# A change to a kernel

A Trainium2 kernel in raw Bass. Each change is traced through the code before it is run; then its result is given, and at the end why.

## The inputs

From the reference program:

~~~python
D_MODEL = 1024
BATCH = 1
SEQ = 2048
DEPTH = 1
DEC_BATCH = 8
DEC_SEQ = 4
PAST_LEN = 16384
PAGE_SIZE = 128
M_HEADS = 4
M_QK_DIM = 64
M_V_DIM = 128
M_WIDTH = M_HEADS * M_V_DIM
M_CHUNK = 128
FORGET_BIAS = 3.0
A_HEADS = 8
A_KV_HEADS = 2
A_GROUP = A_HEADS // A_KV_HEADS
A_HEAD_DIM = 64
A_WIDTH = A_HEADS * A_HEAD_DIM
WINDOW = 128
ROPE_THETA = 10000.0
D_FF = 2816
CONV_W = 3
EPS = 1e-6
SPLIT_SIZES = (M_HEADS * M_QK_DIM, M_HEADS * M_QK_DIM, M_WIDTH, M_WIDTH, M_HEADS, M_HEADS,
               A_WIDTH, A_KV_HEADS * A_HEAD_DIM, A_KV_HEADS * A_HEAD_DIM, 2 * D_MODEL)
D_IN_PROJ = sum(SPLIT_SIZES)
kernel_name = "hybrid_mlstm_swa_convffn_step"
F32 = jnp.float32
_drawn_inputs = setup_inputs
def setup_inputs(seed: int = 0) -> dict:
    key = jax.random.key(seed)
    ks = jax.random.split(key, 24)
    nrm = jax.random.normal
    D = D_MODEL
    return {
        "x_prompt": nrm(ks[0], (BATCH, SEQ, D), F32),
        "x_sample": nrm(ks[1], (DEC_BATCH, DEC_SEQ, D), F32),
        "state_mlstm_C": 0.5 * nrm(ks[2], (DEPTH, DEC_BATCH, M_HEADS, M_QK_DIM, M_V_DIM), F32),
        "state_mlstm_n": 0.5 * nrm(ks[3], (DEPTH, DEC_BATCH, M_HEADS, M_QK_DIM), F32),
        "state_mlstm_m": nrm(ks[4], (DEPTH, DEC_BATCH, M_HEADS), F32),
        "cache_swa_k": nrm(ks[5], (DEPTH, DEC_BATCH, WINDOW, A_KV_HEADS, A_HEAD_DIM), F32),
        "cache_swa_v": nrm(ks[6], (DEPTH, DEC_BATCH, WINDOW, A_KV_HEADS, A_HEAD_DIM), F32),
        "state_ffn_conv": nrm(ks[7], (DEPTH, DEC_BATCH, CONV_W - 1, 2 * D_FF), F32),
        "g_mix": 1.0 + 0.05 * nrm(ks[8], (DEPTH, D), F32),
        "w_in": nrm(ks[9], (DEPTH, D, D_IN_PROJ), F32) * D ** -0.5,
        "b_igate": 0.1 * nrm(ks[10], (DEPTH, M_HEADS), F32),
        "b_fgate": FORGET_BIAS + 0.5 * nrm(ks[11], (DEPTH, M_HEADS), F32),
        "g_mhead": 1.0 + 0.05 * nrm(ks[12], (DEPTH, M_HEADS, M_V_DIM), F32),
        "a_sinks": 0.5 * nrm(ks[13], (DEPTH, A_KV_HEADS, A_GROUP), F32),
        "w_a": nrm(ks[14], (DEPTH, M_WIDTH, D), F32) * M_WIDTH ** -0.5,
        "w_b": nrm(ks[15], (DEPTH, A_WIDTH, D), F32) * A_WIDTH ** -0.5,
        "w_out": nrm(ks[16], (DEPTH, D, D), F32) * D ** -0.5,
        "g_ffn": 1.0 + 0.05 * nrm(ks[17], (DEPTH, D), F32),
        "w_up": nrm(ks[18], (DEPTH, D, 2 * D_FF), F32) * D ** -0.5,
        "w_conv": nrm(ks[19], (DEPTH, CONV_W, 2 * D_FF), F32) * CONV_W ** -0.5,
        "b_conv": 0.02 * nrm(ks[20], (DEPTH, 2 * D_FF), F32),
        "w_down": nrm(ks[21], (DEPTH, D_FF, D), F32) * D_FF ** -0.5,
        "g_final": 1.0 + 0.05 * nrm(ks[22], (D,), F32),
    }
def setup_inputs(seed=0):
    import zlib
    import numpy as np
    out = dict(_drawn_inputs(seed))
    spreads = {}
    factors = {'g_mhead': 3.567, 'a_sinks': 122.508, 'b_conv': 3.761}
    for name, (base, spread) in spreads.items():
        noise = np.random.default_rng([zlib.crc32(name.encode()), seed]).standard_normal(out[name].shape)
        drawn = base * np.exp(spread * noise) if base else spread * noise
        out[name] = __import__('jax').numpy.asarray(drawn.astype(out[name].dtype))
    for name, factor in factors.items():
        out[name] = (out[name] * factor).astype(out[name].dtype)
    return out
~~~

## The kernel

This version passes the check below. Parts that the changes do not touch are left out, as marked.

~~~python
from contextlib import ExitStack
import concourse.bass as bass
from concourse import mybir
F32 = mybir.dt.float32
F32R = mybir.dt.float32r
ALU = mybir.AluOpType
ACT = mybir.ActivationFunctionType
AX = mybir.AxisListType
P = 128
D = 1024
KT = D // P
SEQ = 2048
CHUNKS = SEQ // P
SEQS, STEPS = 8, 4
SAMP = SEQS * STEPS
MH, DK, DV = 4, 64, 128
DA = DV + 1
AH, KVH, HD = 8, 2, 64
AG = AH // KVH
WIN = 128
FF = 2816
FT = FF // P
# ... lines 23 to 27 left out
def constants():
# ... lines 29 to 51 left out
    at, n = {}, 0
    for k, v in parts.items():
        at[k] = (n, n + v.shape[1])
        n += v.shape[1]
    return at, np.concatenate([np.asarray(v, np.float32) for v in parts.values()], 1)
CAT, _C = constants()
ROWS = [(0, C_QK, 512), (512, C_MV, 512), (1024, C_AQ, 512), (1536, C_AK, 264)]
WROW = 1800
GROUP_A = 2
def project_phase(nc, a, scratch, ctx, ev, sb, pb):
    def wait(engine, name, count):
        if not (isinstance(count, int) and count <= 0):
            engine.wait_ge(ev(name), count)
# ... lines 65 to 69 left out
    half = sb("a_half", [P, 1])
# ... lines 71 to 75 left out
    xh = [sb(f"a_xh{i}", [P, KT, P], F32R) for i in range(2)]
    xl = [sb(f"a_xl{i}", [P, KT, P], F32R) for i in range(2)]
# ... lines 78 to 91 left out
    def _(sp):
# ... lines 93 to 97 left out
        def weights(j):
            if j >= NP:
                return
            _, c0, w = ROWS[j]
# ... lines 102 to 125 left out
    def _(pe):
# ... lines 127 to 142 left out
        for i, (n, j) in enumerate(order):
            c0, _, w = ROWS[j]
# ... lines 145 to 155 left out
    def _(act):
        def square(n):
            if n >= N:
                return
            wait(act, f"x_in{n % 2}", 16 * (n // 2 + 1))
            wait(act, "ssum_ready", n)
            act.activation(xsq[:], xt[n % 2][:], ACT.Square).then_inc(ev("xsq_ready"), 1)
        def x_high(n):
            if n >= N:
                return
            wait(act, "xn_ready", n + 1)
            wait(act, "proj", last_of(n - 2) if n > 1 else 0)
            act.activation(xh[n % 2][:], xn[n % 2][:], ACT.Copy).then_inc(ev("x_hi"), 1)
        def w_high(j):
            if j >= NP:
                return
            c0, _, w = ROWS[j]
# ... lines 173 to 181 left out
        for i, (n, j) in enumerate(order):
# ... lines 183 to 187 left out
            c0, _, w = ROWS[j]
# ... lines 189 to 193 left out
    def _(dve):
# ... lines 195 to 221 left out
        def w_low(j):
            if j >= NP:
                return
            c0, _, w = ROWS[j]
# ... lines 226 to 242 left out
    def _(pool):
# ... lines 244 to 256 left out
SPANS = 5
TB = (SEQ + SAMP) // SPANS
MO = 4
SGN = MO + 2 * KT
# ... lines 261 to 274 left out
def mixer_phase(nc, a, scratch, ctx, ev, sb, pb):
    def wait(engine, name, count):
        if not (isinstance(count, int) and count <= 0):
            engine.wait_ge(ev(name), count)
    N = CHUNKS + 1
    xns, prs, hhs, sgs = scratch["normed"], scratch["rows"], scratch["mixed"], scratch["gates"]
    cst = sb("cst", [P, _C.shape[1]])
    K = lambda name, r=P: cst[0:r, CAT[name][0]:CAT[name][1]]
    small_b = sb("small_b", [P, 8])
    sink = sb("sink", [P, AH])
    half = sb("half", [P, 4])
# ... lines 286 to 335 left out
    xh, xl = sb("gxh", [P, KT, TB], F32R), sb("gxl", [P, KT, TB], F32R)
# ... lines 337 to 357 left out
    def _(sp):
        def rows_load(n):
# ... lines 360 to 367 left out
            for dst, c0, w in ((qk[q][:], 0, 512), (va[q][:, :, 0:DV], 512, 512), (ar[q][:], 1024, 776)):
                src = prs[n - 1][:, c0:c0 + w]
                if c0 == 512:
                    src = src.rearrange("p (h d) -> p h d", h=MH)
# ... lines 372 to 392 left out
        def units(n, k):
# ... lines 394 to 472 left out
    def span_high(act, b):
        act.wait_ge(ev("gx_in"), 16 * (b + 1))
        wait(act, "gmm", SGN * b)
        for k in range(KT):
            act.activation(xh[:, k, :], xst[:, k, :], ACT.Copy).then_inc(ev("gx_hi"), 1)
    def unit_high(act, u):
# ... lines 479 to 482 left out
        act.activation(wh[u % GWS][:], raw[u % GRAWS][:], ACT.Copy).then_inc(ev("gw_hi"), 1)
# ... lines 484 to 514 left out
    def gates_dve(dve):
        dve.wait_ge(ev("gz_in"), 48)
        dve.tensor_tensor(gz[:], gz[:], bc(small_b[:, None, :], [P, N, 8]), ALU.add).then_inc(ev("gz_ready"), 1)
        dve.wait_ge(ev("gz_ready"), 1)
        z = gz[:, :, 4:8]
        dve.scalar_tensor_tensor(gn[:], z, -1.0, z, ALU.mult, ALU.min).then_inc(ev("gn_ready"), 1)
# ... lines 521 to 523 left out
        dve.tensor_tensor(gm[:], gm[:], gn[:], ALU.subtract).then_inc(ev("lf_ready"), 1)
# ... lines 525 to 527 left out
        dve.tensor_tensor(acall[:], gz[:, :, 0:4], b, ALU.subtract).then_inc(ev("acall_ready"), 1)
        dve.wait_ge(ev("ball_ready"), 1)
        dve.wait_ge(ev("acall_ready"), 1)
    def gates_act(act):
# ... lines 532 to 534 left out
        act.activation(gn[:], gn[:], ACT.Ln, bias=1.0).then_inc(ev("gl_ready"), 1)
    def gates_pe(pe):
        pe.wait_ge(ev("lf_ready"), 1)
        pe.matmul(p3[:, 0:4 * CHUNKS], K("tri"), gm[:, 0:CHUNKS, :].rearrange("p n h -> p (n h)"), start=True, stop=True)
        pe.matmul(p3[:, 4 * CHUNKS:4 * N], K("tri_s"), gm[:, CHUNKS, :], start=True, stop=True).then_inc(ev("b_done"), 1)
    def rotate(dve, n, q):
# ... lines 541 to 548 left out
        dve.tensor_tensor(s[:, :, H2:HD], r[:, :, 0:H2], bc(sin[:, :, H2:HD], [P, 10, H2]), ALU.mult).then_inc(ev("rot_done"), 1)
# ... lines 550 to 559 left out
    def mix_pe_tr(pe, n, q):
# ... lines 561 to 572 left out
        pe.transpose(P_KT, ak[q][:].rearrange("p a b -> p (a b)"), K("ident")).then_inc(ev("k_tr"), 1)
# ... lines 574 to 586 left out
    def mix_pe_last(pe, n, q, last="last"):
        wait(pe, "mx_ready", n)
        wait(pe, "kt_ready", n)
        pe.matmul(P_LAST, K(last), bm[:], start=True, stop=True).then_inc(ev("last_done"), 1)
# ... lines 591 to 691 left out
    def mix_dve_last(dve, n, q):
# ... lines 693 to 696 left out
        dve.tensor_tensor(wx[:, 4:8], m0[:], P_LAST[:, 4:8], ALU.subtract).then_inc(ev("wx_ready"), 1)
# ... lines 698 to 700 left out
        dve.tensor_tensor(m0[:], m0[:], P_LAST[:, 0:4], ALU.add).then_inc(ev("m_ready"), 1)
    def mix_dve_sm(dve, n, q, i):
# ... lines 703 to 705 left out
        dve.scalar_tensor_tensor(sm[:], p45[:].rearrange("p a (b c) -> p (a b) c", b=2), SCALE,
                                 bc(band[:, None, :], [P, AG, 256]), ALU.mult, ALU.add).then_inc(ev("sm_ready"), 1)
# ... lines 708 to 714 left out
        dve.tensor_tensor(sk[:], sink[:, AG * i:AG * i + AG], smx[:], ALU.subtract).then_inc(ev("sk_ready"), 1)
# ... lines 716 to 723 left out
    def mix_dve_isc(dve, n, q):
        wait(dve, "exo_ready", n)
        dve.tensor_scalar(isc[:], exo[:, 0:4], SCALE, None, ALU.mult).then_inc(ev("isc_ready"), 1)
    def mix_dve_h(dve, n, q):
# ... lines 728 to 734 left out
        dve.scalar_tensor_tensor(dn[:], nu[:, :, DV], -1.0, nu[:, :, DV], ALU.mult, ALU.max).then_inc(ev("dabs_ready"), 1)
# ... lines 736 to 742 left out
        dve.tensor_tensor(hn[:], nu[:, :, 0:DV], bc(rd[:, :, None], [P, MH, DV]), ALU.mult).then_inc(ev("hn_ready"), 1)
    def mix_dve_h2(dve, n, q):
        wait(dve, "hq_ready", n)
        dve.tensor_reduce(hv[:], hq[:], AX.X, ALU.add).then_inc(ev("hv1_ready"), 1)
        wait(dve, "hv1_ready", n)
        dve.tensor_scalar(hv[:], hv[:], 1.0 / DV, EPS, ALU.mult, ALU.add).then_inc(ev("hv2_ready"), 1)
    def mix_dve_h3(dve, n, q):
        wait(dve, "hr_ready", n)
        wait(dve, "hm_tr", n - 1)
        dve.tensor_tensor(hm[:], hn[:], bc(hr[:, :, None], [P, MH, DV]), ALU.mult).then_inc(ev("hm_ready"), 1)
# ... lines 753 to 764 left out
    def mix_dve_ha(dve, n, q, i):
# ... lines 766 to 768 left out
        dve.tensor_tensor(sden[:], ske[:, i, :], pv[:, :, HD], ALU.add).then_inc(ev("sden_ready"), 1)
# ... lines 770 to 773 left out
        dve.tensor_tensor(ha[:, 256 * i:256 * i + 256].rearrange("p (j d) -> p j d", j=AG), pv[:, :, 0:HD],
                          bc(srd[:, :, None], [P, AG, HD]), ALU.mult).then_inc(ev("ha_ready"), 1)
    def mix_act_tr(act, n, q):
        wait(act, "qk_tr", n)
        wait(act, "inter_done", n - 1)
        act.activation(qkt[:], p45[:, 0, :].rearrange("p (a b) -> p a b", a=4), ACT.Copy).then_inc(ev("qkt_ready"), 1)
        wait(act, "aq_tr", n)
        wait(act, "sc_done", 2 * n - 2)
        act.activation(aqt[:], p45[:, 1, :].rearrange("p (a b) -> p a b", a=4), ACT.Copy).then_inc(ev("aqt_ready"), 1)
        wait(act, "k_tr", n)
        wait(act, "sc_done", 2 * n - 2)
        act.activation(ktr[:, q, :], P_KT, ACT.Copy).then_inc(ev("kt_ready"), 1)
# ... lines 786 to 794 left out
    def mix_act_w(act, n, q):
# ... lines 796 to 801 left out
        act.activation(decp[DK:P, :], wxo[DK:P, 5:8:2], ACT.Copy).then_inc(ev("decp_ready"), 1)
# ... lines 803 to 809 left out
    def mix_act_st(act, n, q):
        wait(act, "s_tr", n)
        wait(act, "intra_done", n - 1)
        act.activation(st[:], p3[:].rearrange("p (a b) -> p a b", a=4), ACT.Copy).then_inc(ev("st_ready"), 1)
    def mix_act_hm(act, n, q):
        wait(act, "hm_tr", n)
        hh_stored(act, n - 2, q)
        act.activation(ht[q][:, 0:4, :], p3[:].rearrange("p (a b) -> p a b", a=4), ACT.Copy).then_inc(ev("hmt_ready"), 1)
# ... lines 818 to 821 left out
    def mix_pool_v(pool, n, q):
        rows_ready(pool, n)
        wait(pool, "pv_done", 2 * n - 2)
        pool.tensor_tensor(var[:, q, :, 0:HD], ar[q][:, 640:768].rearrange("p (h d) -> p h d", h=KVH), bc(K("ones")[:, 0:1, None], [P, KVH, HD]), ALU.mult).then_inc(ev("vr_ready"), 1)
    def mix_pool_kw(pool, n, q):
        wait(pool, "wxo_ready", n)
        wait(pool, "cup", n - 1)
        pool.tensor_tensor(kw[:], qk[q][:, 256:512].rearrange("p (h d) -> p h d", h=MH),
                           bc(wxo[:, 0:4, None], [P, MH, DK]), ALU.mult).then_inc(ev("kw_ready"), 1)
    def mix_pool_h1(pool, n, q):
        wait(pool, "hn_ready", n)
        wait(pool, "hv1_ready", n - 1)
        pool.tensor_tensor(hq[:], hn[:], hn[:], ALU.mult).then_inc(ev("hq_ready"), 1)
    def mix_pool_h2(pool, n, q):
        wait(pool, "hv2_ready", n)
        wait(pool, "hm_ready", n - 1)
        pool.tensor_tensor(hr[:], hv[:], half[:, 0:4], ALU.pow).then_inc(ev("hr_ready"), 1)
# ... lines 839 to 845 left out
    def samp_act_kc(act):
        act.wait_ge(ev("kc_tr"), 1)
        act.activation(kct[:], p45[:].rearrange("p a (b c) -> p (a b) c", b=4), ACT.Copy).then_inc(ev("kct_ready"), 1)
    def samp_dve_q(dve):
        wait(dve, "qkt_ready", N)
        wait(dve, "aqt_ready", N)
        wait(dve, "gx_lo", KT * SPANS)
# ... lines 853 to 871 left out
    def samp_dve_sm(dve, i):
# ... lines 873 to 885 left out
        dve.tensor_tensor(sk[R], sink[R, AG * i:AG * i + AG], smx[R], ALU.subtract).then_inc(ev("sk_ready"), 1)
# ... lines 887 to 893 left out
    def samp_dve_pt(dve, i):
        wait(dve, "p_tr", 2 * N - 1 + i)
        wait(dve, "pv_done", 2 * N - 2 + i)
        src = p45[:, 0, 0:256].rearrange("p (j s t) -> p j s t", j=AG, s=2)
# ... lines 898 to 932 left out
    def samp_pool_kw(pool):
        wait(pool, "kw_ready", N)
        wait(pool, "gx_lo", KT * SPANS)
# ... lines 936 to 961 left out
    def _(pe):
# ... lines 963 to 1014 left out
    def _(dve):
# ... lines 1016 to 1081 left out
    def _(act):
# ... lines 1083 to 1119 left out
    def _(pool):
        pool.memset(half[:], -0.5).then_inc(ev("half_ready"), 1)
# ... lines 1122 to 1139 left out
T = PT + BS * STEPS
GT, GROUPS = 6, 3
LAST = FT - GT * GROUPS
SPANS = 5
TB = (SEQ + SAMP) // SPANS
# ... lines 1145 to 1152 stand in the diff
    t0, t1 = TB * b, min(TB * b + TB, SEQ)
    out = []
    for h in range(BLOCKS):
        lo, hi = max(t0, h * PT), min(t1, h * PT + PT)
        if lo < hi:
            out.append((h, lo - h * PT, hi - h * PT, lo - t0))
# ... lines 1159 to 1197 stand in the diff
    return 2 * b + 2 if b < END else 2 * SPANS - 1
def ffn_phase(nc, a, scratch, ctx, ev, sb, pb):
    def wait(engine, name, count):
        if not (isinstance(count, int) and count <= 0):
            engine.wait_ge(ev(name), count)
    hhs, sgs = scratch["mixed"], scratch["gates"]
# ... lines 1204 to 1206 left out
    ghd = sb("f_ghd", [P, MO])
    taps = sb("f_taps", [P, FT, 8])
    cst = sb("f_cst", [P, BLOCKS, FT, 16])
    oc = sb("f_oc", [P, BLOCKS, FT, 20])
    raw = [sb(f"f_raw{i}", [P, KT * P]) for i in range(RAWS)]
# ... lines 1212 to 1226 stand in the diff
    def samp(t):
        return t[:, 2 + WEND:UW].rearrange("p (s j) -> p s j", s=SEQS)
    def shifted(b, flat, t, j):
        w = WEND if b == END else TB
        out = [(flat[:, 0:w], t[:, j:j + w])]
        if b == END:
            out.append((flat[:, WEND:TB].rearrange("p (s j) -> p s j", s=SEQS), samp(t)[:, :, j:j + STEPS]))
        return out
    def by_half(t, j):
# ... lines 1236 to 1243 stand in the diff
            if kind == "branch":
                return a["w_br"][i].rearrange("s p c -> p s c")
# ... lines 1246 to 1254 stand in the diff
            kind, b, i = PLAN[v]
            s, w = v % RAWS, tiles_of(kind, i) * P
            wait(sp, "w_lo", v - RAWS + 1)
            dst = raw[s][:, 0:w]
            if kind == "branch":
                dst = dst.rearrange("p (s c) -> p s c", s=2)
# ... lines 1261 to 1275 stand in the diff
                             a["xb"][h].rearrange("k p t -> p k t")[:, :, lo:hi]).then_inc(ev("xr_in"), 16)
        def result(b, k):
            wait(sp, "rinv_used", KT * final_at(b) + k + 1)
            for h, lo, hi, at in halves(b):
                sp.dma_start(a["o_y"][h, k][:, lo:hi], xres[b % 2][:, k, at:at + hi - lo]).then_inc(ev("y_out"), 16)
        stored = lambda b: 16 * KT * sum(len(halves(i)) for i in range(b))
        heads_in(0)
        for v in range(RAWS):
# ... lines 1284 to 1290 stand in the diff
        residual(0)
        for h in range(BLOCKS):
# ... lines 1293 to 1308 stand in the diff
            result(END, k)
        sp.wait_ge(ev("tail_ready"), 2 * FT * SPANS)
        for h in range(BLOCKS):
            sp.dma_start(a["o_conv"][1 + h].rearrange("f p c -> p f c"), oc[:, h]).then_inc(ev("oc_out"), 16)
        sp.wait_ge(ev("oc_out"), 16 * BLOCKS)
# ... lines 1314 to 1325 stand in the diff
            wait(pe, "rt_ready", n)
            pe.matmul(stp[:, 0:TB], ones[:], acc[:], start=True, stop=True).then_inc(ev("st_done"), 1)
        pe.wait_ge(ev("fones_ready"), 1)
# ... lines 1329 to 1342 stand in the diff
                product(v, q, 0, KT, mh, ml, 0)
                if i == KT - 1 and b == 0:
                    column_sum(norm1_at(0))
            elif kind == "up":
                if i == 0:
                    wait(pe, "x_lo", KT * (b + 1))
                product(v, q, 0, KT, xh, xl, 0)
# ... lines 1350 to 1360 stand in the diff
    def _(act):
        def high(v):
            if v >= len(PLAN):
                return
            s, w = v % RAWS, tiles_of(PLAN[v][0], PLAN[v][2]) * P
            wait(act, f"w_in{s}", 16 * (v // RAWS + 1))
            if v >= WS:
                wait(act, "mm_done", DONE[v - WS])
            act.activation(wh[v % WS][:, 0:w], raw[s][:, 0:w], ACT.Copy).then_inc(ev("w_hi"), 1)
        def square(n, o, b):
            wait(act, "acc_ready", KT * n + o - 1)
            act.activation(sq[o % 2][:], xres[b % 2][:, o, :], ACT.Square).then_inc(ev("sq_ready"), 1)
        def root(n):
            act.wait_ge(ev("st_done"), n + 1)
            wait(act, "rinv_used", KT * n)
            act.activation(rinv[:], stp[:, 0:TB], ACT.Sqrt, bias=eps[:], scale=1.0 / D).then_inc(ev("rt_ready"), 1)
        def outgates(b):
            wait(act, "sgm_in", 16 * (b + 1))
# ... lines 1379 to 1416 stand in the diff
            h_high(0, k)
        for v in range(WS - 1):
            high(v)
        act.wait_ge(ev("f_par"), 16 * (4 + BLOCKS))
        gates(0, 0)
        for v, (kind, b, i) in enumerate(PLAN):
            high(v + WS - 1)
            q = BANK[v]
            if kind == "branch":
                if i + 1 < KT:
                    gates(b, i + 1)
                if i:
                    mixed_high(b, i - 1)
# ... lines 1430 to 1478 stand in the diff
        def low(v):
            if v >= len(PLAN):
                return
            s, n, w = v % RAWS, v % WS, tiles_of(PLAN[v][0], PLAN[v][2]) * P
            wait(dve, "w_hi", v + 1)
            dve.tensor_tensor(wl[n][:, 0:w], raw[s][:, 0:w], wh[n][:, 0:w].bitcast(F32), ALU.subtract
                              ).then_inc(ev("w_lo"), 1)
# ... lines 1486 to 1500 stand in the diff
            dve.reciprocal(rinv[:], rinv[:]).then_inc(ev("rinv_ready"), 1)
            dve.wait_ge(ev("rinv_ready"), n + 1)
        def normed(t, src, k, g):
            return dve.scalar_tensor_tensor(t, src[:, k, :], g[:, k:k + 1], rinv[:], ALU.mult, ALU.mult
                                            ).then_inc(ev("rinv_used"), 1)
        def x_normed(b, k):
            wait(dve, "x_lo", KT * b + k - 3)
            normed(u[k // 2 % 2][k % 2][:, 0:TB], xres[b % 2], k, gffn)
# ... lines 1509 to 1512 left out
        def x_split(b, k0, k1):
            wait(dve, "tail_ready", 2 * FT * b)
            for k in range(k0, k1 + 1):
                if k < k1:
                    x_normed(b, k)
                if k > k0:
# ... lines 1519 to 1538 stand in the diff
        dve.memset(oc[:], 0.0).then_inc(ev("fones_ready"), 1)
        dve.wait_ge(ev("f_par"), 16 * (4 + BLOCKS))
        for k in range(MO):
            h_gate(0, k)
        for k in (4, 5, 6, 7, 0, 1, 2, 3):
            h_low(0, k)
        for v in range(WS - 1):
            low(v)
        residuals = 0
        for v, (kind, b, i) in enumerate(PLAN):
            low(v + WS - 1)
            q = BANK[v]
# ... lines 1551 to 1565 stand in the diff
                    dve.wait_ge(ev("xr_in"), 16 * residuals)
                wait(dve, "mm_done", DONE[v])
                dve.tensor_tensor(xres[b % 2][:, i, :], p, xres[b % 2][:, i, :], ALU.add).then_inc(ev(f"ps_read{q % PSB}"), 1)
                if b == 0 and i == KT - 1:
# ... lines 1570 to 1602 stand in the diff
    @block.gpsimd
    def _(pool):
        def copy(dst, src):
            unit = ones[:, 0:1] if len(src.shape) == 2 else (ones[:, 0:1, None] if len(src.shape) == 3 else ones[:, 0:1, None, None])
            return pool.tensor_tensor(dst, src, unit.to_broadcast(list(src.shape)), ALU.mult)
        def total(n, o):
            wait(pool, "sq_ready", KT * n + o + 1)
            if o:
                wait(pool, "acc_ready", KT * n + o)
                pool.tensor_tensor(acc[:], acc[:], sq[o % 2][:], ALU.add).then_inc(ev("acc_ready"), 1)
            else:
                wait(pool, "st_done", n)
                copy(acc[:], sq[0][:]).then_inc(ev("acc_ready"), 1)
        def mix(b, o):
# ... lines 1617 to 1649 stand in the diff
        for v, (kind, b, i) in enumerate(PLAN):
            if kind == "branch":
                mix(b, i)
            elif kind == "out":
                total(norm1_at(b), i)
            elif kind == "up":
                if i == 0:
                    for s in range(2):
                        head(b, 0, s)
# ... lines 1659 to 1673 stand in the diff
        "rows": nc.dram_tensor("proj_rows", [CHUNKS + 1, P, WROW], F32).ap(),
        "mixed": nc.dram_tensor("mixer_rows", [P, KT, SEQ + SAMP], F32).ap(),
        "gates": nc.dram_tensor("gate_rows", [SPANS, SGN, P, TB], F32).ap(),
    }
    def phase(program, tag):
        events = {}
        def ev(name):
            if name not in events:
                events[name] = nc.alloc_semaphore(tag + name)
            return events[name]
# ... lines 1684 to 1692 left out
def kernel(**inputs):
# ... lines 1694 to 1711 left out
    up = tiled(g["w_up"][0], KT).reshape(2, FT, P, KT * P).transpose(1, 0, 2, 3)
    dn = g["w_down"][0]
    w_dn = np.stack([tiled(dn[i * GT * P:(i + 1) * GT * P], GT) for i in range(GROUPS)])
    w_dl = tiled(dn[GROUPS * GT * P:], LAST)
    taps = np.concatenate([g["w_conv"][0], g["b_conv"]], 0).reshape(4, 2, FT, P).transpose(2, 3, 1, 0).reshape(FT, P, 8)
# ... lines 1717 to 1760 left out
~~~

## The check

Each version is built for the chip and then run in the instruction-level simulator with its race detector on. The run must end, and the outputs must be finite and agree with the reference within bounds. A version can fail by a data race, a semaphore race, a deadlock, NaN or inf, wrong values, a read of memory that it has not written, or a refusal by the build. The simulator fills memory that was never written with NaN and refuses most reads of bytes that still belong to an earlier tile.

## Change 1, to the kernel above

~~~diff
--- before.py
+++ after.py
@@ -1145,8 +1145,10 @@
 END = SPANS - 1
 WEND = TB - SAMP
 UW = 2 + WEND + SEQS * (2 + STEPS)
-GSLOTS = 2 * GT
-RAWS, WS, PSB = 3, 3, 6
+PARTS = (LAST,) + (GT,) * GROUPS
+BEGIN = [sum(PARTS[:p]) for p in range(len(PARTS) + 1)]
+TILE = list(range(GT * GROUPS, FT)) + list(range(GT * GROUPS))
+RAWS, WS, PSB, SGS = 3, 3, 6, 3
 MO = 4
 SGN = MO + 2 * KT
 def halves(b):
@@ -1159,39 +1161,36 @@
     if b == END:
         out += [(h, PT, T, WEND + h * BS * STEPS) for h in range(BLOCKS)]
     return out
-DOWN = [(o, 0) for o in range(3)] + [(o, 1) for o in range(3)] + [(o, g) for o in range(3, KT) for g in range(2)]
-PIECES_DN = len(DOWN)
 def plan():
     units = [("branch", 0, i) for i in range(KT)] + [("out", 0, i) for i in range(KT)]
     for b in range(SPANS):
-        units += [("up", b, i) for i in range(2 * GSLOTS)]
-        units += [("down", b, i) for i in range(PIECES_DN)]
-        units += [("up", b, i) for i in range(2 * GSLOTS, 2 * FT)]
-        units += [("down", b, i) for i in range(PIECES_DN, PIECES_DN + 6)]
-        if b < END:
-            units += [("branch", b + 1, i) for i in range(KT)] + [("out", b + 1, i) for i in range(KT)]
-        units += [("down", b, i) for i in range(PIECES_DN + 6, 2 * PIECES_DN)]
+        more = [("branch", b + 1, i) for i in range(KT)] + [("out", b + 1, i) for i in range(KT)] if b < END else []
+        at = 0
+        for p in range(len(PARTS)):
+            stop = BEGIN[p + 1] + (p + 1 < len(PARTS))
+            units += [("up", b, i) for i in range(2 * at, 2 * stop)]
+            at = stop
+            mine, more = more[:(4, 4, 6, 2)[p]], more[(4, 4, 6, 2)[p]:]
+            if p + 1 == len(PARTS):
+                units += mine
+                mine = []
+            for o in range(KT):
+                units.append(("down", b, KT * p + o))
+                if mine and (o % 2 == 1 or len(mine) > 7 - o):
+                    units.append(mine.pop(0))
+            units += mine
     return units
-def down_of(i):
-    return (i // PIECES_DN,) + DOWN[i % PIECES_DN] + (i % PIECES_DN,)
+def part_of(r):
+    return next(p for p in range(len(PARTS)) if r < BEGIN[p + 1])
 PLAN = plan()
 AT = {u: v for v, u in enumerate(PLAN)}
 DONE, BANK = [], []
-_banks, _open = 0, {}
 for _kind, _b, _i in PLAN:
-    DONE.append((DONE[-1] if DONE else 0) + (2 if _kind == "branch" else 1))
-    if _kind == "down" and down_of(_i)[2] == 1:
-        BANK.append(_open[_b, down_of(_i)[0], down_of(_i)[1]])
-        continue
-    BANK.append(_banks)
-    if _kind == "down":
-        _open[_b, down_of(_i)[0], down_of(_i)[1]] = _banks
-    _banks += 2 if _kind == "branch" else 1
+    _two = _kind == "branch"
+    BANK.append(BANK[-1] + (2 if PLAN[len(BANK) - 1][0] == "branch" else 1) if BANK else 0)
+    DONE.append((DONE[-1] if DONE else 0) + (2 if _two else 1))
 def tiles_of(kind, i):
-    if kind != "down":
-        return KT
-    p, _, g, _ = down_of(i)
-    return LAST if p == 1 and g == 1 else GT
+    return KT if kind != "down" else PARTS[i // KT]
 def norm1_at(b):
     return 0 if b == 0 else 2 * b - 1
 def final_at(b):
@@ -1212,15 +1211,16 @@
     wh = [sb(f"f_wh{i}", [P, KT * P], F32R) for i in range(WS)]
     wl = [sb(f"f_wl{i}", [P, KT * P], F32R) for i in range(WS)]
     xh, xl = sb("f_xh", [P, KT, TB], F32R), sb("f_xl", [P, KT, TB], F32R)
+    hh, hl = sb("f_hh", [P, KT, TB], F32R), sb("f_hl", [P, KT, TB], F32R)
     mh, ml = sb("f_mh", [P, KT, TB], F32R), sb("f_ml", [P, KT, TB], F32R)
-    gh, gl = sb("f_gh", [P, GSLOTS, TB], F32R), sb("f_gl", [P, GSLOTS, TB], F32R)
+    gh, gl = sb("f_gh", [P, GT, TB], F32R), sb("f_gl", [P, GT, TB], F32R)
     xres = [sb(f"f_xres{i}", [P, KT, TB]) for i in range(2)]
     u = [[sb(f"f_u{s}{i}", [P, UW]) for s in range(2)] for i in range(2)]
     c = [[sb(f"f_c{s}{i}", [P, TB]) for s in range(2)] for i in range(2)]
     sq = [sb(f"f_sq{i}", [P, TB]) for i in range(2)]
     acc, rinv = sb("f_acc", [P, TB]), sb("f_rinv", [P, TB])
     sgm = sb("f_sgm", [P, MO, TB])
-    sgi = [[sb(f"f_sgi{s}{i}", [P, TB]) for s in range(2)] for i in range(2)]
+    sgi = [[sb(f"f_sgi{s}{i}", [P, TB]) for s in range(2)] for i in range(SGS)]
     ps = [pb(f"f_ps{i}", [P, 512]) for i in range(PSB)]
     stp = pb("f_st", [P, 512])
     block = ctx.enter_context(nc.Block())
@@ -1236,8 +1236,9 @@
         return t[:, 2 + WEND:UW].rearrange("p (h s j) -> p h s j", h=BLOCKS, s=BS)[:, :, :, j:j + 2]
     def evacuated(engine, q):
         engine.wait_ge(ev(f"ps_read{q % PSB}"), q // PSB + 1)
-    def down_bank(b, p, o):
-        return BANK[AT["down", b, PIECES_DN * p + DOWN.index((o, 0))]]
+    def part_stored(engine, b, p):
+        engine.wait_ge(ev("mm_done"), DONE[AT["down", b, KT * p + KT - 1]])
+    last_up = lambda b: DONE[AT["up", b, 2 * FT - 1]]
     @block.sync
     def _(sp):
         def source(kind, b, i):
@@ -1246,9 +1247,8 @@
             if kind == "out":
                 return a["w_out"][i]
             if kind == "up":
-                return a["w_up"][i // 2, i % 2]
-            p, o, g, _ = down_of(i)
-            return a["w_dl"][o] if (p, g) == (1, 1) else a["w_dn"][2 * p + g, o]
+                return a["w_up"][TILE[i // 2], i % 2]
+            return a["w_dl"][i % KT] if i < KT else a["w_dn"][i // KT - 1, i % KT]
         def load(v):
             if v >= len(PLAN):
                 return
@@ -1261,15 +1261,16 @@
             sp.dma_start(dst, source(kind, b, i)).then_inc(ev(f"w_in{s}"), 16)
         def heads_in(b):
             for j in range(2):
-                sp.dma_start(xl[:, MO * j:MO * j + MO, :].bitcast(F32), hhs[:, MO * j:MO * j + MO, TB * b:TB * b + TB]
+                sp.dma_start(hl[:, MO * j:MO * j + MO, :].bitcast(F32), hhs[:, MO * j:MO * j + MO, TB * b:TB * b + TB]
                              ).then_inc(ev(f"hh_in{j}"), 16)
         def outgates_in(b):
             wait(sp, "h_lo", KT * b)
             sp.dma_start(sgm[:], sgs[b, 0:MO].rearrange("f p t -> p f t")).then_inc(ev("sgm_in"), 16)
         def gates_in(b, o):
-            wait(sp, "mixed", KT * b + o - 1)
+            n = KT * b + o
+            wait(sp, "mixed_lo", n - SGS + 1)
             for s in range(2):
-                sp.dma_start(sgi[o % 2][s][:], sgs[b, MO + 2 * o + s]).then_inc(ev(f"sg_in{o % 2}"), 16)
+                sp.dma_start(sgi[n % SGS][s][:], sgs[b, MO + 2 * o + s]).then_inc(ev(f"sg_in{n % SGS}"), 16)
         def residual(b):
             for h, lo, hi, at in halves(b):
                 sp.dma_start(xres[b % 2][:, :, at:at + hi - lo],
@@ -1284,7 +1285,8 @@
             load(v)
         outgates_in(0)
         sp.dma_start(ghd[:], a["g_mhead"].rearrange("(k p) -> p k", p=P), allow_slow_non_contiguous=True).then_inc(ev("f_par"), 16)
-        gates_in(0, 0)
+        for o in range(2):
+            gates_in(0, o)
         sp.dma_start(taps[:], a["taps"].rearrange("f p c -> p f c")).then_inc(ev("f_par"), 16)
         sp.dma_start(gffn[:], a["g_ffn"]).then_inc(ev("f_par"), 16)
         sp.dma_start(gfin[:], a["g_final"]).then_inc(ev("f_par"), 16)
@@ -1293,16 +1295,17 @@
             sp.dma_start(cst[:, h], a["conv_state"][h].rearrange("f p c -> p f c")).then_inc(ev("f_par"), 16)
         for v, (kind, b, i) in enumerate(PLAN):
             load(v + RAWS)
-            if kind == "branch" and i + 1 < KT:
-                gates_in(b, i + 1)
-            if kind == "down" and i == PIECES_DN and b < END:
-                wait(sp, "mm_done", DONE[AT["up", b, 2 * FT - 1]])
-                heads_in(b + 1)
-                outgates_in(b + 1)
-                gates_in(b + 1, 0)
+            ahead = v + (2 if v + 2 < KT else 3)
+            if ahead < len(PLAN) and PLAN[ahead][0] == "branch" and (v + 2 < KT or PLAN[ahead][1] > 0):
+                gates_in(PLAN[ahead][1], PLAN[ahead][2])
+            if (kind, i) == ("out", 0) and b == 0 or (kind, i) == ("up", 2 * BEGIN[3] + 4) and b + 2 < SPANS:
+                n = 1 if kind == "out" else b + 2
+                wait(sp, "mm_done", DONE[AT["branch", n - 1, KT - 1]])
+                heads_in(n)
+                outgates_in(n)
             if kind == "up" and b > 0 and 16 <= i < 24:
                 result(b - 1, i - 16)
-            if kind == "up" and b < END and i == 30:
+            if kind == "up" and b < END and i == 26:
                 wait(sp, "y_out", stored(b))
                 residual(b + 1)
         for k in range(KT):
@@ -1314,12 +1317,12 @@
         sp.wait_ge(ev("y_out"), stored(SPANS))
     @block.tensor
     def _(pe):
-        def product(v, q, col, K, xhi, xlo, k0, first=True, last=True):
+        def product(v, q, col, K, xhi, xlo, k0):
             s, n = v % WS, q % PSB
             for k in range(K):
                 for j, (w, x) in enumerate(((wh, xhi), (wh, xlo), (wl, xhi))):
                     mm = pe.matmul(ps[n][:, 0:TB], w[s][:, (col + k) * P:(col + k) * P + P], x[:, k0 + k, :],
-                                   start=(first and k == 0 and j == 0), stop=(last and k == K - 1 and j == 2))
+                                   start=(k == 0 and j == 0), stop=(k == K - 1 and j == 2))
             mm.then_inc(ev("mm_done"), 1)
         def column_sum(n):
             wait(pe, "acc_ready", KT * (n + 1))
@@ -1329,14 +1332,13 @@
         for v, (kind, b, i) in enumerate(PLAN):
             wait(pe, "w_lo", v + 1)
             q = BANK[v]
-            if kind != "down" or down_of(i)[2] == 0:
-                wait(pe, f"ps_read{q % PSB}", q // PSB)
+            wait(pe, f"ps_read{q % PSB}", q // PSB)
             if kind == "branch":
                 if i == 0:
                     wait(pe, "h_lo", KT * (b + 1))
-                product(v, q, 0, MO, xh, xl, 0)
+                product(v, q, 0, MO, hh, hl, 0)
                 wait(pe, f"ps_read{(q + 1) % PSB}", (q + 1) // PSB)
-                product(v, q + 1, MO, MO, xh, xl, MO)
+                product(v, q + 1, MO, MO, hh, hl, MO)
             elif kind == "out":
                 if i == 0:
                     wait(pe, "mixed_lo", KT * (b + 1))
@@ -1350,11 +1352,11 @@
                 if i == 10 and b > 0:
                     column_sum(final_at(b - 1))
             else:
-                p, o, g, at = down_of(i)
-                if at < 6:
-                    wait(pe, "g_lo", FT * b + min(FT, GSLOTS * p + GT * (g + 1)))
-                product(v, q, 0, tiles_of(kind, i), gh, gl, GT * g, first=(g == 0), last=(g == 1))
-                if p == 1 and at == 7 and b < END:
+                p, o = i // KT, i % KT
+                if o == 0:
+                    wait(pe, "g_lo", FT * b + BEGIN[p + 1])
+                product(v, q, 0, PARTS[p], gh, gl, 0)
+                if p + 1 == len(PARTS) and o == 1 and b < END:
                     column_sum(norm1_at(b + 1))
         column_sum(final_at(END))
     @block.scalar
@@ -1379,38 +1381,41 @@
             act.activation(sgm[:], sgm[:], ACT.Sigmoid).then_inc(ev("sgm_ready"), 1)
         def gates(b, o):
             n = KT * b + o
-            wait(act, f"sg_in{o % 2}", 32 * (n // 2 + 1))
-            act.activation(sgi[o % 2][0][:], sgi[o % 2][0][:], ACT.Sigmoid).then_inc(ev("sg_ready"), 1)
-            act.activation(sgi[o % 2][1][:], sgi[o % 2][1][:], ACT.Sigmoid).then_inc(ev("sg_ready"), 1)
+            wait(act, f"sg_in{n % SGS}", 32 * (n // SGS + 1))
+            for s in range(2):
+                act.activation(sgi[n % SGS][s][:], sgi[n % SGS][s][:], ACT.Sigmoid).then_inc(ev("sg_ready"), 1)
         def h_high(b, k):
             if k < MO:
                 wait(act, "h_gated", MO * b + k + 1)
             else:
                 wait(act, "hh_in1", 16 * (b + 1))
-            act.activation(xh[:, k, :], sgm[:, k, :] if k < MO else xl[:, k, :].bitcast(F32), ACT.Copy).then_inc(ev("h_hi"), 1)
+            act.activation(hh[:, k, :], sgm[:, k, :] if k < MO else hl[:, k, :].bitcast(F32), ACT.Copy).then_inc(ev("h_hi"), 1)
         def mixed_high(b, o):
             wait(act, "mixed", KT * b + o + 1)
-            act.activation(mh[:, o, :], c[o % 2][0][:], ACT.Copy).then_inc(ev("mixed_hi"), 1)
+            act.activation(mh[:, o, :], sgi[(KT * b + o) % SGS][0][:], ACT.Copy).then_inc(ev("mixed_hi"), 1)
         def x_high(b, k):
             wait(act, "rinv_used", KT * norm1_at(b) + k + 1)
             act.activation(xh[:, k, :], u[k // 2 % 2][k % 2][:, 0:TB], ACT.Copy).then_inc(ev("x_hi"), 1)
-        def g_high(b, f):
-            wait(act, "hid_ready", FT * b + f + 1)
-            act.activation(gh[:, f % GSLOTS, :], c[f % 2][0][:], ACT.Copy).then_inc(ev("g_hi"), 1)
-        def evacuate(b, f, s, q):
-            n = FT * b + f
+        def g_high(b, r):
+            wait(act, "hid_ready", FT * b + r + 1)
+            p = part_of(r)
+            if (b, p) != (0, 0):
+                part_stored(act, *((b, p - 1) if p else (b - 1, len(PARTS) - 1)))
+            act.activation(gh[:, r - BEGIN[p], :], c[r % 2][0][:], ACT.Copy).then_inc(ev("g_hi"), 1)
+        def evacuate(b, r, s, q):
+            n, f = FT * b + r, TILE[r]
             wait(act, f"conv{s}", n - 1)
             wait(act, "tail_ready", 2 * (n - 2) + s + 1)
             wait(act, "g_lo", n - 1)
             p = ps[q % PSB][:, 0:TB]
-            for flat, wide in shifted(b, p, u[f % 2][s], 2):
+            for flat, wide in shifted(b, p, u[r % 2][s], 2):
                 ins = act.activation(wide, flat, ACT.Copy)
             ins.then_inc(ev("u_ready"), 1)
-            act.activation(c[f % 2][s][:], p, ACT.Identity, bias=taps[:, f, 4 * s + 3:4 * s + 4],
+            act.activation(c[r % 2][s][:], p, ACT.Identity, bias=taps[:, f, 4 * s + 3:4 * s + 4],
                            scale=taps[:, f, 4 * s + 2:4 * s + 3]).then_inc(ev(f"ps_read{q % PSB}"), 1)
-        def gelu(b, f):
-            wait(act, "conv0", FT * b + f + 1)
-            act.activation(c[f % 2][0][:], c[f % 2][0][:], ACT.Gelu).then_inc(ev("gelu_ready"), 1)
+        def gelu(b, r):
+            wait(act, "conv0", FT * b + r + 1)
+            act.activation(c[r % 2][0][:], c[r % 2][0][:], ACT.Gelu).then_inc(ev("gelu_ready"), 1)
         act.wait_ge(ev("fones_ready"), 1)
         outgates(0)
         for k in (4, 5, 6, 7, 0, 1, 2, 3):
@@ -1430,49 +1435,45 @@
             elif kind == "out":
                 if i == 0:
                     mixed_high(b, KT - 1)
-                else:
-                    evacuated(act, q - 1)
-                    square(norm1_at(b), i - 1, b)
+                if b > 0 and i == 6:
+                    g_high(b - 1, FT - 1)
+                evacuated(act, q)
+                square(norm1_at(b), i, b)
                 if i == KT - 1:
-                    evacuated(act, q)
-                    square(norm1_at(b), i, b)
                     if b == 0:
                         root(norm1_at(0))
                         for k in range(KT):
                             x_high(0, k)
             elif kind == "up":
-                f, s = i // 2, i % 2
+                r, s = i // 2, i % 2
                 if b > 0 and i < KT:
-                    evacuated(act, down_bank(b - 1, 1, i))
                     square(final_at(b - 1), i, b - 1)
+                if b < END and i < KT:
+                    if i == 0:
+                        outgates(b + 1)
+                    h_high(b + 1, (i + MO) % KT)
                 if b > 0 and i == 10:
                     root(final_at(b - 1))
                 wait(act, "mm_done", DONE[v])
-                evacuate(b, f, s, q)
+                evacuate(b, r, s, q)
                 if s:
-                    gelu(b, f)
-                elif f % GSLOTS:
-                    g_high(b, f - 1)
+                    gelu(b, r)
+                elif r:
+                    g_high(b, r - 1)
             else:
-                p, o, g, at = down_of(i)
-                if at == 0:
-                    g_high(b, (GSLOTS, FT)[p] - 1)
-                if p == 1 and b < END:
-                    if at == 2:
-                        outgates(b + 1)
-                    if at in (3, 4, 5):
-                        for k in ((4, 5, 6), (7, 0, 1), (2, 3))[at - 3]:
-                            h_high(b + 1, k)
-                    if at == 5:
-                        gates(b + 1, 0)
-                    if at == 7:
-                        root(norm1_at(b + 1))
-                    if at in (8, 10):
-                        for k in range(2 * at - 16, 2 * at - 12):
-                            x_high(b + 1, k)
-                if p == 1 and b == END and g == 1:
-                    evacuated(act, q)
-                    square(final_at(END), o, b)
+                p, o = i // KT, i % KT
+                if p + 1 == len(PARTS):
+                    if o == 0 and b == END:
+                        g_high(b, FT - 1)
+                    if b < END:
+                        if o == 1:
+                            root(norm1_at(b + 1))
+                        if o in (3, 5):
+                            for k in range(2 * o - 6, 2 * o - 2):
+                                x_high(b + 1, k)
+                    else:
+                        evacuated(act, q)
+                        square(final_at(END), o, b)
         root(final_at(END))
     @block.vector
     def _(dve):
@@ -1486,15 +1487,15 @@
         def h_gate(b, k):
             wait(dve, "hh_in0", 16 * (b + 1))
             wait(dve, "sgm_ready", b + 1)
-            dve.scalar_tensor_tensor(sgm[:, k, :], xl[:, k, :].bitcast(F32), ghd[:, k:k + 1], sgm[:, k, :], ALU.mult, ALU.mult
+            dve.scalar_tensor_tensor(sgm[:, k, :], hl[:, k, :].bitcast(F32), ghd[:, k:k + 1], sgm[:, k, :], ALU.mult, ALU.mult
                                      ).then_inc(ev("h_gated"), 1)
         def h_low(b, k):
             wait(dve, "h_hi", KT * b + (k + 5 if k < MO else k - 3))
-            src = sgm[:, k, :] if k < MO else xl[:, k, :].bitcast(F32)
-            dve.tensor_tensor(xl[:, k, :], src, xh[:, k, :].bitcast(F32), ALU.subtract).then_inc(ev("h_lo"), 1)
+            src = sgm[:, k, :] if k < MO else hl[:, k, :].bitcast(F32)
+            dve.tensor_tensor(hl[:, k, :], src, hh[:, k, :].bitcast(F32), ALU.subtract).then_inc(ev("h_lo"), 1)
         def mixed_low(b, o):
             wait(dve, "mixed_hi", KT * b + o + 1)
-            dve.tensor_tensor(ml[:, o, :], c[o % 2][0][:], mh[:, o, :].bitcast(F32), ALU.subtract
+            dve.tensor_tensor(ml[:, o, :], sgi[(KT * b + o) % SGS][0][:], mh[:, o, :].bitcast(F32), ALU.subtract
                               ).then_inc(ev("mixed_lo"), 1)
         def invert(n):
             dve.wait_ge(ev("rt_ready"), n + 1)
@@ -1519,20 +1520,21 @@
                     x_low(b, k - 1)
         def y_normed(b, k):
             normed(xres[b % 2][:, k, :], xres[b % 2], k, gfin)
-        def taps_of(b, f, s):
-            n = FT * b + f
+        def taps_of(b, r, s):
+            n, f = FT * b + r, TILE[r]
             tap = lambda j: taps[:, f, 4 * s + j:4 * s + j + 1]
             wait(dve, "head_ready", 2 * n + s + 1)
-            for o, t in shifted(b, c[f % 2][s], u[f % 2][s], 1):
+            for o, t in shifted(b, c[r % 2][s], u[r % 2][s], 1):
                 ins = dve.scalar_tensor_tensor(o, t, tap(1), o, ALU.mult, ALU.add)
             ins.then_inc(ev("tap1"), 1)
             wait(dve, "tap1", 2 * n + s + 1)
-            for o, t in shifted(b, c[f % 2][s], u[f % 2][s], 0):
+            for o, t in shifted(b, c[r % 2][s], u[r % 2][s], 0):
                 ins = dve.scalar_tensor_tensor(o, t, tap(0), o, ALU.mult, ALU.add)
             ins.then_inc(ev(f"conv{s}"), 1)
-        def g_low(b, f):
-            wait(dve, "g_hi", FT * b + f + 1)
-            dve.tensor_tensor(gl[:, f % GSLOTS, :], c[f % 2][0][:], gh[:, f % GSLOTS, :].bitcast(F32), ALU.subtract
+        def g_low(b, r):
+            wait(dve, "g_hi", FT * b + r + 1)
+            slot = r - BEGIN[part_of(r)]
+            dve.tensor_tensor(gl[:, slot, :], c[r % 2][0][:], gh[:, slot, :].bitcast(F32), ALU.subtract
                               ).then_inc(ev("g_lo"), 1)
         dve.memset(ones[:], 1.0)
         dve.memset(eps[:], EPS)
@@ -1551,15 +1553,17 @@
             p = ps[q % PSB][:, 0:TB]
             if kind == "branch":
                 wait(dve, "sg_ready", 2 * (KT * b + i + 1))
-                wait(dve, "mixed_lo", KT * b + i - 1)
+                g0, g1 = sgi[(KT * b + i) % SGS]
                 wait(dve, "mm_done", DONE[v] - 1)
-                dve.tensor_tensor(c[i % 2][0][:], sgi[i % 2][0][:], p, ALU.mult).then_inc(ev(f"ps_read{q % PSB}"), 1)
+                dve.tensor_tensor(g0[:], g0[:], p, ALU.mult).then_inc(ev(f"ps_read{q % PSB}"), 1)
                 if i:
                     mixed_low(b, i - 1)
                 wait(dve, "mm_done", DONE[v])
-                dve.tensor_tensor(c[i % 2][1][:], sgi[i % 2][1][:], ps[(q + 1) % PSB][:, 0:TB], ALU.mult
+                dve.tensor_tensor(g1[:], g1[:], ps[(q + 1) % PSB][:, 0:TB], ALU.mult
                                   ).then_inc(ev(f"ps_read{(q + 1) % PSB}"), 1)
             elif kind == "out":
+                if b > 0 and i == 6:
+                    g_low(b - 1, FT - 1)
                 if i == 0:
                     mixed_low(b, KT - 1)
                     residuals += len(halves(b))
@@ -1570,33 +1574,31 @@
                     invert(norm1_at(0))
                     x_split(0, 0, KT)
             elif kind == "up":
-                f, s = i // 2, i % 2
+                r, s = i // 2, i % 2
+                if b < END and i < KT:
+                    if i < MO:
+                        h_gate(b + 1, i)
+                    h_low(b + 1, (i + MO) % KT)
                 if b > 0 and i == 11:
                     invert(final_at(b - 1))
                 if b > 0 and 12 <= i < 20:
                     y_normed(b - 1, i - 12)
                 evacuated(dve, q)
-                taps_of(b, f, s)
-                if s == 0 and f % GSLOTS:
-                    g_low(b, f - 1)
+                taps_of(b, r, s)
+                if s == 0 and r:
+                    g_low(b, r - 1)
             else:
-                half, o, g, at = down_of(i)
-                if at == 0:
-                    g_low(b, (GSLOTS, FT)[half] - 1)
-                if half == 1 and b < END:
-                    if at == 3:
-                        for k in range(MO):
-                            h_gate(b + 1, k)
-                    if at in (3, 4, 5):
-                        for k in ((4, 5, 6), (7, 0, 1), (2, 3))[at - 3]:
-                            h_low(b + 1, k)
-                    if at == 7:
-                        invert(norm1_at(b + 1))
-                    if at in (8, 10):
-                        x_split(b + 1, 2 * at - 16, 2 * at - 12)
-                if g == 1:
-                    wait(dve, "mm_done", DONE[v])
-                    dve.tensor_tensor(xres[b % 2][:, o, :], p, xres[b % 2][:, o, :], ALU.add).then_inc(ev(f"ps_read{q % PSB}"), 1)
+                part, o = i // KT, i % KT
+                if part + 1 == len(PARTS):
+                    if o == 0 and b == END:
+                        g_low(b, FT - 1)
+                    if b < END:
+                        if o == 2:
+                            invert(norm1_at(b + 1))
+                        if o in (3, 5):
+                            x_split(b + 1, 2 * o - 6, 2 * o - 2)
+                wait(dve, "mm_done", DONE[v])
+                dve.tensor_tensor(xres[b % 2][:, o, :], p, xres[b % 2][:, o, :], ALU.add).then_inc(ev(f"ps_read{q % PSB}"), 1)
         invert(final_at(END))
         for k in range(KT):
             y_normed(END, k)
@@ -1617,33 +1619,33 @@
             q = BANK[AT["branch", b, o]]
             for j in (0, 1):
                 evacuated(pool, q + j)
-            t = c[o % 2]
+            t = sgi[(KT * b + o) % SGS]
             pool.tensor_tensor(t[0][:], t[0][:], t[1][:], ALU.add).then_inc(ev("mixed"), 1)
-        def head(b, f, s):
-            n = FT * b + f
+        def head(b, r, s):
+            n, f = FT * b + r, TILE[r]
             wait(pool, f"conv{s}", n - 1)
             wait(pool, "x_lo", KT * (b + 1))
             wait(pool, "tail_ready", 2 * (n - FT) + s + 1)
-            t = u[f % 2][s]
+            t = u[r % 2][s]
             ins = copy(t[:, 0:2], oc[:, 1, f, 2 * s:2 * s + 2])
             if b == END:
                 ins = copy(by_half(t, 0), cst[:, :, f, 8 * s:8 * s + 8].rearrange("p h (s j) -> p h s j", s=BS))
             ins.then_inc(ev("head_ready"), 1)
-        def tail(b, f, s):
-            n = FT * b + f
+        def tail(b, r, s):
+            n, f = FT * b + r, TILE[r]
             wait(pool, "u_ready", 2 * n + s + 1)
             wait(pool, "head_ready", 2 * n + s + 1)
-            t, w = u[f % 2][s], WEND if b == END else TB
+            t, w = u[r % 2][s], WEND if b == END else TB
             ins = copy(oc[:, 1, f, 2 * s:2 * s + 2], t[:, w:w + 2])
             if b == END:
                 ins = copy(oc[:, :, f, 4 + 8 * s:12 + 8 * s].rearrange("p h (s j) -> p h s j", s=BS),
                            by_half(t, STEPS))
             ins.then_inc(ev("tail_ready"), 1)
-        def product(b, f):
-            n = FT * b + f
+        def product(b, r):
+            n = FT * b + r
             wait(pool, "gelu_ready", n + 1)
             wait(pool, "conv1", n + 1)
-            t = c[f % 2]
+            t = c[r % 2]
             pool.tensor_tensor(t[0][:], t[0][:], t[1][:], ALU.mult).then_inc(ev("hid_ready"), 1)
         pool.wait_ge(ev("fones_ready"), 1)
         pool.wait_ge(ev("f_par"), 16 * (4 + BLOCKS))
@@ -1659,15 +1661,15 @@
                 if b > 0 and i < KT:
                     total(final_at(b - 1), i)
                 if i % 2:
-                    f = i // 2
+                    r = i // 2
                     for s in range(2):
-                        tail(b, f, s)
+                        tail(b, r, s)
                     for s in range(2):
-                        if f + 1 < FT:
-                            head(b, f + 1, s)
-                    product(b, f)
-            elif b == END and down_of(i)[0] == 1 and down_of(i)[2] == 1:
-                total(final_at(END), down_of(i)[1])
+                        if r + 1 < FT:
+                            head(b, r + 1, s)
+                    product(b, r)
+            elif b == END and i // KT + 1 == len(PARTS):
+                total(final_at(END), i % KT)
 def build(nc, a):
     scratch = {
         "normed": nc.dram_tensor("xn_rows", [P, KT, (CHUNKS + 1) * P], F32).ap(),
~~~

### Trace

1. The hunks in order.
- Constants: `GSLOTS` goes; `PARTS`, `BEGIN`, `TILE` and `SGS = 3` arrive.
- Plan: `DOWN` goes; the down product becomes four closed groups, and the next span's branch and out units are interleaved; `DONE` and `BANK` are rebuilt.
- Tiles: `hh`, `hl` added, `gh`, `gl` cut to 6 slots, `sgi` 2 to 3 pairs.
- SP: sources through `TILE`, heads into `hl`, `gates_in` on a ring of 3, moved triggers.
- PE: `product` always closes its group; branch reads `hh`/`hl`; new `g_lo` wait.
- ACT: `gates`, `h_high`, `mixed_high`, `g_high`, `evacuate` re-indexed; the calls in out, up and down are rearranged.
- DVE and Pool: the same re-indexing; the mix is done in place in `sgi`.

2. Constants. FT = 22, so `PARTS` = (4, 6, 6, 6), `BEGIN` = [0, 4, 10, 16, 22], and `TILE` = 18..21 then 0..17. `source` for down gives `w_dl` for i < 8 (4 tiles) and `w_dn[i // 8 - 1]` afterwards. Those are the tiles that rows 0..3 and then 4..21 hold. The weights match the rows.

3. Space. TB = 416, so one row is 1664 B. The cut of `gh`/`gl` saves 12 × 1664 = 19968 B, `hh`/`hl` add 26624 B and `sgi` adds 3328 B: net +9984 B. The printed tiles: weights 36864, four pairs-of-8 (xh/xl, hh/hl, mh/ml, xres) 106496, gh/gl 19968, u 6944, c 6656, sq, acc and rinv 6656, sgm 6656, sgi 9984, making 200224 B. With two blocks, taps, cst and oc add 7040 B. That is 207264 B against about 208 KiB; the left-out small vectors and `ones` appear to need under 1 KiB. It should fit.

4. Plan, span b < END. Part 0: up 0..9, then down 0..7 with branch 0..3 of b+1 after o = 1, 3, 5, 7. Part 1: up 10..21, down 8..15 with branch 4..7. Part 2: up 22..33, down 16..23 with out 0..5 after o = 1, 3, 4, 5, 6, 7. Part 3: up 34..43, out 6, out 7, down 24..31. All 8 branch and 8 out units appear, in order.

5. Banks. `BANK[-1] + (2 if PLAN[len(BANK) - 1][0] == "branch" else 1)` tests the previous unit, so each q is used once. Branch increments `ps_read` for q and q+1 on DVE, out and down once on DVE, up once on ACT. PE waits `q // PSB`, so the ring of 6 stays counted. Closed.

6. Is a g slot overwritten while PE reads it? Row 4 (slot 0, part 1) is split at up 10, after down 0..7; `g_high` first waits `part_stored(b, 0)`, and `g_low` follows `g_hi`. Row 21 of span b−1 is split at out 6 of b, ahead of down 24, on both engines. At b = END both split it at o == 0 of the last part. PE waits `g_lo` for `BEGIN[p + 1]`. Closed.

7. Heads. `heads_in(1)` waits `mm_done` for branch (0, 7), so PE has finished with `hh`/`hl`. ACT up 0..7 runs `outgates(1)` and `h_high` for k = 4..7, 0..3; DVE runs `h_gate` at 0..3 and `h_low` alongside. PE waits `h_lo` 16 at branch (1, 0). Counts agree.

8. The gate ring on SP. `gates_in(0, 0)` and `(0, 1)` precede the loop; v = 0..5 load (0, 2)..(0, 7). For later spans `ahead = v + 3` reaches all eight branch units. Load n goes to slot n % 3 and increments `sg_in{n % 3}` by 32 in all. For n = 8 (b = 1, o = 0): slot 2, wait `mixed_lo` ≥ 6, and completion brings `sg_in2` to 96.

9. The gate ring on ACT. Who calls `gates` for each n? `gates(0, 0)` stands before the loop. The unchanged branch code has `if i + 1 < KT: gates(b, i + 1)`, which gives o = 1..7 only. The old `gates(b + 1, 0)` stood in the down branch, at `if at == 5:`, and that block is removed. The new out code calls `mixed_high`, `g_high`, `evacuated`, `square`, `root`, `x_high`; the new up code calls `square`, `outgates(b + 1)`, `h_high`, `root`, `evacuate`, `gelu`, `g_high`; the new down code calls `g_high`, `root`, `x_high`, `evacuated`, `square`. None calls `gates(b + 1, 0)`. So for b ≥ 1, o = 0 gets neither its sigmoid nor the only wait on its load.

10. Consequence at branch (1, 0), which follows down (0, 0, o = 1). DVE does `wait(dve, "sg_ready", 2 * (KT * b + i + 1))` = 18. Span 0 supplied 16. At this unit ACT runs `gates(1, 1)`, n = 9, slot 0, waiting `sg_in0` ≥ 128, and its two increments take `sg_ready` to 18. DVE proceeds on `sgi[8 % 3]` = `sgi[2]`, reading and writing `g0` there.

11. Is the load of n = 8 ordered before that DVE access by any other route? Its sole increment is on `sg_in2`. ACT waits on `sg_in2` at n = 2 and 5 for 32 and 64, and next at n = 11 for 128, issued at branch (1, 2), after this access. SP waits `mixed_lo`, never `sg_in`. Load n = 9 follows n = 8 on the SP queue, but its increments are on `sg_in0`. So no wait on `sg_in2` stands between the DMA write of `sgi[2][0]` and the DVE read and in-place write; the same holds for `sgi[2][1]`.

12. What follows if that were let through? For i = 0..6 ACT has supplied 18 + 2i, exactly what DVE asks. At i = 7 DVE asks 32, while `gates(1, 7)` left 30 and branch 7 adds nothing. The next increment is in branch (2, 0). On ACT, out (1, 0) stands first and waits `mixed` 16, which Pool gives only after DVE evacuates branch (1, 7). DVE and ACT then wait on each other for ever. The values of o = 0 would also lack their sigmoid.

13. Remaining places. Final squares lost `evacuated(act, down_bank(...))`. For o ≤ 4 the `rinv_used` waits at o = 5 follow the DVE adds; for o = 5..7 the `conv0` wait in `evacuate` at up 4 does. `x_high` overwrites `xh` only after `tail_ready` has covered every up. The residual load at up 26 waits `y_out` for results issued at up 16..23.

14. Weighing. The lost `gates(b + 1, 0)` has two likely effects. The access to `sgi[2]` at branch (1, 0), with no wait on `sg_in2` for the load of n = 8 before it, comes seven branch units before the deadlock at branch (1, 7), and the race detector is on. The forecast is a data race first, with the deadlock behind it.

Verdict before the run: it fails with a data race (chance of passing: 3 in 100).

### Result

The version deadlocked.

~~~text
DeadlockException: Deadlock detected!
simulate(): machine quiescent with 8 timeline(s) still parked — deadlock:
  Core 0: ACT waits for SP, SP waits for DVE, DVE waits for ACT.
  Core 0: ACT is stuck at I-24674 (Activation, kernel.py:1386): f_sg_in0 (Sem107) is 128 and must be >= 160. SP I-12465 (DMACopy, kernel.py:1273) would add 16, but comes 10 instructions after I-12445, where SP is stuck; 19 more instructions would add to it.
  Core 0: SP is stuck at I-12445 (DMACopy, kernel.py:1261): f_w_lo (Sem110) is 40 and must be >= 41. DVE I-28576 (TensorTensor, kernel.py:1485) would add 1, but comes 4 instructions after I-28569, where DVE is stuck; 419 more instructions would add to it.
  Core 0: DVE is stuck at I-28569 (EventSemaphore, just before kernel.py:1558): f_sg_ready (Sem135) is 22 and must be >= 24. ACT I-24674 (Activation, kernel.py:1386) would add 1, but ACT is stuck at it; 49 more instructions would add to it.
  Core 0: PL is stuck at I-31760 (EventSemaphore, just before kernel.py:1623): f_ps_read0 (Sem120) is 8 and must be >= 9. ACT I-24732 (Activation, kernel.py:1414) would add 1, but comes 39 instructions after I-24674, where ACT is stuck; 75 more instructions would add to it.
  Core 0: PE is stuck at I-14457 (EventSemaphore, just before kernel.py:1324): f_w_lo (Sem110) is 40 and must be >= 41. DVE I-28576 (TensorTensor, kernel.py:1485) would add 1, but comes 4 instructions after I-28569, where DVE is stuck; 419 more instructions would add to it.
~~~

## Trying a fix

ACT stands in `gates(1, 4)`, n = 12, which needs `f_sg_in0` 160. Branch (1, 3) is unit 37 and branch (1, 4) unit 52, so SP issues that load only in iteration 49. SP is in `load(43)`, needing `f_w_lo` 41; DVE has run `low(39)` and stands at unit 37, wanting `f_sg_ready` 24 against 22. Step 9's lost `gates(b + 1, 0)` leaves that count two short. Supplying it alone is not enough: ACT would still hold back `high(40)`, hence `low(40)` and SP. The interleaved PLAN turned `gates(b, i + 1)`, formerly one unit ahead, into a wait fifteen units ahead. A repair must call `gates` for every o, including 0, no earlier than SP's lead allows. Looking one unit ahead in PLAN does both; adding only the lost call does not.

~~~diff
--- before.py
+++ after.py
@@ -1428,7 +1428,7 @@
             high(v + WS - 1)
             q = BANK[v]
+            if v + 1 < len(PLAN) and PLAN[v + 1][0] == "branch":
+                gates(PLAN[v + 1][1], PLAN[v + 1][2])
             if kind == "branch":
-                if i + 1 < KT:
-                    gates(b, i + 1)
                 if i:
                     mixed_high(b, i - 1)
~~~

Every branch unit now gets its sigmoids one unit earlier, two units after SP issues its load in later spans; n = 8 is called at unit 27, its load at 25. The load's `mixed_lo` wait counts row n - 3, whose `mixed_high` ACT has already run. `sg_ready` reaches 2(n + 1), and `gates(1, 0)` now waits for the load of step 11. Span 0 keeps its order, no space is added. The risk is a race or wrong value that the deadlock hid in later units; it weighs less. Chance of passing: 83 in 100.

The patched version passed the check.

The run confirms that the patched version ends, agrees and shows no race; it was not run on a chip. The patch cures both faults: the lookahead wait and the lost o = 0 call. It gives up the sigmoids' longer lead where branch units stand apart. That "adding only the lost call" fails comes from the code, as no run tested it. "Fifteen units ahead" holds for branch (1, 4); most split neighbours stand three apart.

## Why change 1 failed

The case turns on this: an in-order engine must not wait for a load whose issue, on another queue, still depends on that engine's later work. The rule comes from the code; a chip would hang on these waits, as the Trainium skill's hang page says of unsatisfiable waits. Before the change a span's eight branch units were consecutive, so the next index was also the next unit.

The trace in hindsight. Step 12 went wrong: "For i = 0..6 ACT has supplied 18 + 2i". It assumed that `gates(1, 4)` could finish at branch (1, 3). Step 8 had noted that loads use `ahead = v + 3` but only counted them, and step 4 had listed the twelve up units between branches 3 and 4. Setting the unit of the wait against the iteration of the load, with `wait(sp, "w_lo", v - RAWS + 1)` between, would have shown the cycle.

Step 9 found a real defect: o = 0 loses its sigmoid. DVE had passed its access to `sgi[2]` when the run stopped, and no race was reported, so the ranking in step 14 failed. Step 14 also repeated the wrong place: the deadlock came at branch (1, 3), not at branch (1, 7). The patched version does not have the defect of step 9, since `gates(1, 0)` now runs in the unit before branch (1, 0). The space sum in step 3 recounts correctly.

To carry over. When a plan's consecutive units are split apart, recheck each "next index" lookahead: compare the unit at which an engine waits for a load with the unit at which the load is issued, and see whether the issuing queue needs the waiting engine in between.
